# A change to a kernel

A Trainium2 kernel in raw Bass. Each change is traced through the code before it is run; then its result is given, and at the end why.

## The inputs

From the reference program:

~~~python
D_MODEL = 1024
BATCH = 1
SEQ = 256
DEPTH = 1
DEC_BATCH = 8
DEC_SEQ = 8
PAST_LEN = 2048
PAGE_SIZE = 128
GLA_HEADS = 4
GLA_DK = D_MODEL // 8
GLA_DV = D_MODEL // 4
GLA_KEY = GLA_HEADS * GLA_DK
GLA_VAL = GLA_HEADS * GLA_DV
GATE_RANK = 16
GATE_NORMALIZER = 16.0
GLA_CHUNK = 64
RMS_EPS = 1e-6
POOL_GROUPS = 4
POOL_WIDTH = D_MODEL // 2
POOL_GC = POOL_WIDTH // POOL_GROUPS
POOL_WINDOWS = (2, 4, 8, 16)
POOL_WMAX = 16
POOL_BUF = POOL_WMAX - 1
N_EXPERTS = 32
TOP_K = 4
D_FF = D_MODEL
SWIGLU_LIMIT = 7.0
GLU_ALPHA = 1.702
MOE_BLOCK = 128
LN_EPS = 1e-5
DEEPNORM_ALPHA = (2.0 * DEPTH) ** 0.25
DEEPNORM_BETA = (8.0 * DEPTH) ** -0.25
IN_SIZES = (GLA_KEY, GLA_KEY, GLA_VAL, GATE_RANK, GLA_VAL, POOL_WIDTH, D_MODEL, D_MODEL)
N_IN = sum(IN_SIZES)
kernel_name = 'gla_pool_gated_moe_deepnorm_step'
~~~

The reference program's inputs, by name, type and shape:

~~~text
x_prompt: float32 [1, 256, 1024]
x_sample: float32 [8, 8, 1024]
state_gla: float32 [1, 8, 4, 128, 256]
state_pool: float32 [1, 8, 15, 512]
w_in: float32 [1, 1024, 5648]
w_gk2: float32 [1, 16, 512]
b_gk: float32 [1, 512]
gla_norm_w: float32 [1, 256]
w_branch_gla: float32 [1, 1024, 1024]
w_pool_grp: float32 [1, 4, 128, 128]
pool_scale: float32 [1, 512]
w_branch_pool: float32 [1, 512, 1024]
b_gates: float32 [1, 2048]
w_out: float32 [1, 1024, 1024]
ln1_g: float32 [1, 1024]
ln1_b: float32 [1, 1024]
w_router: float32 [1, 1024, 32]
b_router: float32 [1, 32]
w_gu: float32 [1, 32, 1024, 2048]
b_gu: float32 [1, 32, 2048]
w_down: float32 [1, 32, 1024, 1024]
b_down: float32 [1, 32, 1024]
ln2_g: float32 [1, 1024]
ln2_b: float32 [1, 1024]
~~~

## The kernel

This version passes the check below. Parts that the changes do not touch are left out, as marked.

~~~python
from contextlib import ExitStack
import concourse.bass as bass
from concourse import mybir
D = 1024
KC = D // 128
NP, B, L = 256, 8, 8
NS = B * L
NT = NP + NS
HEADS, DK, DV = 4, 128, 256
C = 64
PBUF = 15
NE, TOPK = 32, 4
CAP = 64
PASSES = NT // CAP
RANKS = 24
# ... lines 16 to 18 left out
TILES = [(0, 128), (128, 128), (256, 64)]
ORDER = (2, 0, 1)
RING = 8
HIGH = 8
XLOW = 10
MORE = 4
MORE_AT = 12
SLOTS = (MORE_AT + MORE) // 2
UNIT = 2048
WIDE = 2 * UNIT
PAIR = 2 * WIDE
# ... lines 30 to 37 left out
UP_UNITS, DOWN_UNITS = KC // 2, KC // 4
EXP_UNITS = UP_UNITS + DOWN_UNITS
# ... lines 40 to 65 left out
PERIOD = 4
CST = {}
# ... lines 68 to 70 left out
    CST[_name] = (NCST, _n)
# ... lines 72 to 77 left out
        at, n = CST[name]
# ... lines 79 to 95 left out
    lists = np.stack([ids, (ids // NE) * CAP])
    return c, starts.reshape(128, HEADS * NT), lists.reshape(1, -1)
NID = NE * (PASSES - 1)
# ... lines 99 to 118 left out
CONST = 26624
BGU = CONST + NCST
COLS = BGU + 512
# ... lines 122 to 124 left out
MISC = DEC + 48
ARENA = MISC + 48
# ... lines 127 to 132 left out
RES = 3840
# ... lines 134 to 137 left out
SLOT_T = 8376
WS = 8696
LOW1 = 8704
SG = 9728
HIGH_H = VR
LOW2 = KLT
MX = 14336
RT = 14344
ACTT = 14848
LISTS = ACTT
U1 = 15360
BDR = 15872
GWT = 16896
# ... lines 151 to 160 stand in the diff
    ALU = mybir.AluOpType
    ACT = mybir.ActivationFunctionType
    ds = bass.ds
    with ExitStack() as ctx:
        def sem(name):
            return ctx.enter_context(nc.semaphore(name))
        f32r = mybir.dt.float32r
        with nc.sbuf_tensor("under_x", [128, G], f32), nc.sbuf_tensor("x_alone", [128, KC * NT], f32) as x_alone:
            pass
        with nc.sbuf_tensor("arena_r", [128, ARENA], f32r) as ar_r, \
                nc.sbuf_tensor("ring_r", [128, MORE_AT, UNIT], f32r) as ring_r:
            pass
        ar = ctx.enter_context(nc.sbuf_tensor("arena", [128, ARENA], f32))
        ring = ctx.enter_context(nc.sbuf_tensor("ring", [128, MORE_AT, UNIT], f32))
        with nc.sbuf_tensor("alone_r", [128, WIDE], f32r) as alone_r:
            pass
        alone = ctx.enter_context(nc.sbuf_tensor("alone", [128, WIDE], f32))
        top_idx = ctx.enter_context(nc.sbuf_tensor("top_idx", [128, 8], u32))
        later = ctx.enter_context(nc.sbuf_tensor("later", [1, 2, RANKS], i32))
        n_later = ctx.enter_context(nc.sbuf_tensor("n_later", [1, 8], i32))
        ps = [ctx.enter_context(nc.psum_tensor(f"bank{i}", [128, 512], f32)) for i in range(8)]
        def reg(at, n, *dims, p=128, p0=0):
            v = ar[p0:p0 + p, at:at + n]
            if len(dims) == 1:
                v = v.rearrange("p (a b) -> p a b", a=dims[0])
            if len(dims) == 2:
                v = v.rearrange("p (a b c) -> p a b c", a=dims[0], b=dims[1])
            return v
# ... lines 189 to 191 left out
        ident = cst("ident")
# ... lines 193 to 234 left out
        wr_rows = reg(FOLD + 320, 2 * NE, 2)
        oh1 = reg(OH1, 128)
# ... lines 237 to 244 stand in the diff
        lrt = ar[0:16, KE + 640:KE + 960]
        x_raw = x_alone[:, :].rearrange("p (c t) -> p c t", c=KC)
        bdn_rows = ar[0:3 * NE, BDR:BDR + D]
# ... lines 248 to 251 left out
        cols = reg(COLS, 42)
# ... lines 253 to 261 left out
        actt = reg(ACTT, 512, KC)
        g1 = reg(G1, 512, KC)
        u1 = reg(U1, 512, KC)
        sg = reg(SG, 512, KC)
        hg = reg(G1, 512)
        hu = reg(U1, 512)
        res_parts = (ar_r[:, RES:RES + D], ar_r[:, BDR:BDR + D])
        slot_t = (ar_r[:, SLOT_T:SLOT_T + NT], ar_r[:, GWT:GWT + NT])
        slot_w = reg(WS, 2)
# ... lines 271 to 277 left out
        lists = ar[0:1, LISTS:LISTS + 2 * NID]
# ... lines 279 to 281 left out
        rstd = reg(MISC + 14, 1)
        eps_rms = reg(MISC + 16, 1)
        eps_ln = reg(MISC + 17, 1)
        idxf = reg(MISC + 22, 8)
# ... lines 286 to 298 stand in the diff
        alone_in = sem("alone_in")
        idle_ready = sem("idle_ready")
# ... lines 301 to 309 left out
        ln2_in = sem("ln2_in")
# ... lines 311 to 313 left out
        y_stored = sem("y_stored")
# ... lines 315 to 362 left out
        gwt_ready = sem("gwt_ready")
        lists_ready = sem("lists_ready")
# ... lines 365 to 372 stand in the diff
        later_done = sem("later_done")
        held_again = sem("held_again")
        var_last = sem("var_last")
        std_last = sem("std_last")
        seeded = sem("seeded")
        shift_last = sem("shift_last")
        whitened = sem("whitened")
        gained = sem("gained")
        y_gained = sem("y_gained")
        y_final_0 = sem("y_final_0")
# ... lines 383 to 402 left out
        up_used = sem("up_used")
        down_used = sem("down_used")
# ... lines 405 to 407 left out
        gate_ready = sem("gate_ready")
        swish_ready = sem("swish_ready")
        act_ready = sem("act_ready")
        res_ready = sem("res_ready")
        pieces = sem("pieces")
        added = sem("added")
        blk = sem("blk_step")
# ... lines 415 to 458 left out
        POSITIONS = [XLOW, MORE_AT, MORE_AT + 2, 0, 2, 4, 6, HIGH]
        FIRST_UNITS = [(1, None), (2, None), (0, ("gb", 7)), (3, LAST[MIX_UNITS[-7]]), (4, LAST[MIX_UNITS[-5]]),
# ... lines 461 to 467 stand in the diff
            if pos < 0:
                return alone[:, :]
            s = POSITIONS[pos]
            if s < MORE_AT:
                return ring[:, s:s + 2, :].rearrange("p s n -> p (s n)")
            return reg(MORE_SLOTS + (s - MORE_AT) * UNIT, WIDE)
# ... lines 474 to 483 left out
        def landed(n, m=None):
            if n == LONE:
                return alone_in, 16
            s, value = LANDED[n]
            return filled[s], value if m is None else m * (16 * PERIOD * EXP_UNITS // SLOTS) + value
        def landed_later(pos, b):
            s = POSITIONS[pos]
            return filled[s], b * 16 + 16 * (FILLS[s] + 1)
        def by_chunk(view, t):
            if t == 0:
# ... lines 494 to 501 stand in the diff
            for i in range(2):
                sp.dma_start(x_raw[:, 4 * i:4 * i + 4, :],
                             x_t[:, 4 * i * NT:4 * (i + 1) * NT].rearrange("p (c t) -> p c t", t=NT)).then_inc(x_in[i], 16)
            for n, (kind, i) in enumerate(MIX_UNITS):
                if n == 2:
                    sp.dma_start(wlr, w_lr.rearrange("p (c n) -> p c n", n=16)).then_inc(small_in, 16)
# ... lines 508 to 511 left out
                if n == 0:
                    sp.dma_start(ring[:, 0, 0:UNIT // 2], w_mix[0, :, 0:UNIT // 2]).then_inc(first_half_in, 16)
                    sp.dma_start(ring[:, 0, UNIT // 2:], w_mix[0, :, UNIT // 2:]).then_inc(filled[0], 16)
                else:
                    sp.dma_start(ring[:, n % RING, :], w_mix[n, :, :]).then_inc(filled[n % RING], 16)
                if n == 2 * RING:
                    sp.wait_ge(*full(("v", 3, 2)))
# ... lines 519 to 534 stand in the diff
                       else reg(MORE_SLOTS + (s - MORE_AT) * UNIT, PAIR))
                sp.dma_start(dst, (w_gu if is_up else w_down)[ds(e, 1), j // 2, :, :].rearrange("e p n -> p (e n)"))\
                    .then_inc(filled[s], 16)
            def wait_used(n, m=None):
                was_up, e, j = unit_at(n)
                count = e * (UP_UNITS if was_up else DOWN_UNITS) + j + 1
                if m is not None:
                    count = m * (PERIOD * (UP_UNITS if was_up else DOWN_UNITS)) + count
                sp.wait_ge(up_used if was_up else down_used, count)
# ... lines 544 to 550 stand in the diff
                load_pair(is_up, e if m is None else m * PERIOD + e, j, place(n))
            sp.wait_ge(stored_s, 16 * HEADS)
            sp.wait_ge(stored_p, 16 * HEADS)
            sp.wait_ge(po_ready, 5)
            sp.wait_ge(stored, 16 * 2)
            sp.wait_ge(late_in, 16 * (3 + B))
# ... lines 557 to 562 left out
            with sp.Fori(0, (NE - 3) // PERIOD) as loop:
                m = sp.snap(loop)
                for n in range(FIRST_PAIR, FIRST_PAIR + PERIOD * EXP_UNITS, 2):
# ... lines 566 to 573 stand in the diff
                with sp.Fori(0, count) as b:
                    e = sp.value_load(later[0:1, 1, ds(b, 1)], min_val=0, max_val=NE - 1)
# ... lines 576 to 588 stand in the diff
        @block.gpsimd
        def _(pool):
            pool.wait_ge(filled[1], 16)
            pool.dma_start(starts, c_starts).then_inc(starts_in, 16)
            pool.wait_ge(filled[3], 16)
# ... lines 594 to 618 left out
            for t, (t0, n) in enumerate(TILES):
                src = x_p[0, t0:t0 + n, :] if t < 2 else x_s.rearrange("b s d -> (b s) d")
                pool.dma_start(xr[0:n, t, :], src).then_inc(x_again, 16)
            pool.wait_ge(*full(("grp", 3)))
            pool.dma_start(ln1[0], ln1_g[0:1, :].broadcast_to([128, D])).then_inc(ln1_in, 16)
            pool.dma_start(ln1[1], ln1_b[0:1, :].broadcast_to([128, D])).then_inc(ln1_in, 16)
            pool.wait_ge(*full(("lg", 1)))
# ... lines 626 to 635 stand in the diff
            pool.wait_ge(y_gained, 1)
            nc.gpsimd.tensor_tensor(first, first, ln2[1][:, 0:512], ALU.add).then_inc(y_final_0, 1)
            pool.wait_ge(whitened, 2)
            nc.gpsimd.tensor_tensor(second, second, ln2[0][:, 512:], ALU.mult).then_inc(gained, 1)
            pool.wait_ge(stored, 16 * 2)
            pool.wait_ge(ln2_in, 32)
        @block.tensor
        def _(pe):
            mm = nc.tensor.matmul
# ... lines 645 to 652 left out
            def weights_times(kind, i, rhs, chunks=KC, per_unit=2, between=None):
# ... lines 654 to 657 left out
                f0 = (i % per_unit) * 128
# ... lines 659 to 964 left out
            def expert_up(where, block, gathers=None, between=(), after=(1, 3)):
                for j in range(UP_UNITS):
                    if gathers is not None and j % 2 == 0:
                        pe.wait_ge(xgt_ready, 2 * gathers - 1 + j // 2)
                    pos, landing = where(j)
                    pe.wait_ge(*landing)
                    w = slot_view(pos).rearrange("p (c n) -> p c n", c=2)
                    for c in range(2):
                        for i in range(2):
                            for side in range(2):
                                last = mm(ex[i][side * CAP:(side + 1) * CAP, :],
                                          xgt[:, 2 * j + c, block * CAP:(block + 1) * CAP],
                                          w[:, c, i * D + side * 512:i * D + (side + 1) * 512],
                                          start=j == 0 and c == 0, stop=j == UP_UNITS - 1 and c == 1)
                    last.then_inc(up_used, 1)
                    if between and j in after:
                        between[after.index(j)]()
            def turn_up(idx):
                pe.wait_ge(hg_ready, idx + 1)
                for c in range(4):
                    nc.tensor.transpose(ex[2][:, c * 128:(c + 1) * 128], hg[:, c * 128:(c + 1) * 128], ident)
                pe.wait_ge(hu_ready, idx + 1)
# ... lines 987 to 1003 stand in the diff
                    if j == 0 and between is not None:
                        between()
            def units(is_up, e, m=None):
                def where(j):
                    n = UNIT_SEQ[(is_up, e, j)]
                    return place(n), landed(n, m)
                return where
            def scatter(pair, of_quad, blocks, part):
                pe.wait_ge(res_ready, blocks)
                pe.wait_ge(slot_ready, pair + 1)
                for i in range(3 * part, 3 * part + 3):
                    t, half = i // 2, i % 2
                    t0 = (0, 128, NT - 128)[t]
# ... lines 1017 to 1029 left out
            def down_bias(part):
# ... lines 1031 to 1034 left out
                for i in range(3 * part, 3 * part + 3):
                    t0 = (0, 128, NT - 128)[i // 2]
                    f0 = i % 2 * 512
                    if i >= 3:
# ... lines 1039 to 1051 stand in the diff
                turn_up(e)
                expert_up(units(True, 4 * q + 1, m), 1,
                          between=[turn_weights, lambda: down_bias(0)] if first else [lambda: scatter(2 * quad - 1, 1, e, 0), lambda: scatter(2 * quad - 1, 1, e, 1)])
# ... lines 1055 to 1062 left out
                else:
                    pe.wait_ge(added, 12 * quad - 2)
                    expert_down(e, units(False, 4 * q, m), between=lambda: turn_slots(0))
                turn_up(e + 1)
                def gather_rest():
                    gather_half(1, 1)
# ... lines 1069 to 1074 stand in the diff
                pe.wait_ge(slot_ready, 2 * quad + 1)
                expert_down(e + 1, units(False, 4 * q + 1, m), between=lambda: turn_slots(1))
            def second_pair(q, m=None):
                quad = q if m is None else m + q
# ... lines 1079 to 1081 left out
                expert_up(units(True, 4 * q + 3, m), 3,
                          between=[lambda: scatter(2 * quad, 0, e, 0), lambda: scatter(2 * quad, 0, e, 1)])
# ... lines 1084 to 1093 left out
                expert_down(e + 1, units(False, 4 * q + 3, m))
            def final_pair():
# ... lines 1096 to 1123 stand in the diff
            pe.wait_ge(h_ready, 6)
            last_gather(1)
# ... lines 1126 to 1140 left out
            count = pe.value_load(n_later[0:1, 0:1], min_val=0, max_val=RANKS)
            with pe.If(count > 0):
                pe.sem_inc(pieces, 6)
                with pe.Fori(0, count) as loop:
# ... lines 1145 to 1149 left out
                    expert_up(lambda j: (LATER_AT + j, landed_later(LATER_AT + j, b)), 0, gathers=b + NE // 4 + 2)
                    turn_up(b + NE)
                    expert_down(b + NE, lambda j: (LATER_AT + UP_UNITS + j, landed_later(LATER_AT + UP_UNITS + j, b)))
# ... lines 1153 to 1159 stand in the diff
            steps = [0]
            def link(ins):
                steps[0] += 1
                ins.then_inc(act_step, 1)
                act.wait_ge(act_step, steps[0])
# ... lines 1165 to 1322 left out
            def keep_half(pair, half, count):
                s0 = pair * 128
                act.wait_ge(gathered, 2 * count - 1 + half)
                A(xgt[:, 4 * half:4 * half + 4, s0:s0 + 128], ex[6 + half][:, :].rearrange("p (c s) -> p c s", s=128),
                  ACT.Copy).then_inc(xgt_ready, 1)
            def keep_four(half, count):
                act.wait_ge(gathered, 2 * count - 1 + half)
                for i in range(2):
# ... lines 1331 to 1341 stand in the diff
                    act.wait_ge(act_ready, idx)
                act.wait_ge(up_used, (idx + 1) * UP_UNITS)
                A(hg, ex[0][:, :], ACT.Copy).then_inc(hg_ready, 1)
            def swish(idx):
                act.wait_ge(gate_ready, idx + 1)
                A(sg[:, :, :], g1[:, :, :], ACT.Sigmoid, scale=GLU_ALPHA).then_inc(swish_ready, 1)
            def keep_output(idx, pair, half, count):
                act.wait_ge(slot_ready, count)
                act.wait_ge(down_used, (idx + 1) * DOWN_UNITS)
                p0 = half * CAP
# ... lines 1352 to 1355 left out
            def quad_of_blocks(quad, first=False, last=False):
# ... lines 1357 to 1362 left out
                    keep_half(1, 1, 2)
                keep_slots(0, quad * 2 + 1, (e, e + 1))
# ... lines 1365 to 1391 stand in the diff
                    keep_four(1, quad + 3)
                    swish(e + 3)
# ... lines 1394 to 1404 left out
            with act.Fori(1, NE // 4 - 1) as quad:
                quad_of_blocks(act.snap(quad))
            quad_of_blocks(NE // 4 - 1, last=True)
# ... lines 1408 to 1414 stand in the diff
                    e = act.value_load(later[0:1, 1, ds(b, 1)], min_val=0, max_val=NE - 1)
                    keep_pair(0, b + NE // 4 + 2)
                    keep_slots(0, b + NE // 2 + 1, (e,))
# ... lines 1418 to 1426 stand in the diff
                for half in range(2):
                    A(y[:, 0, half * 512:(half + 1) * 512], held[0][half][:, :], ACT.Identity,
                      scale=rstd2[:, 0:1], bias=shift).then_inc(whitened, 1)
        @block.vector
        def _(dve):
            V = nc.vector
            steps = [0]
            def link(ins):
                steps[0] += 1
                ins.then_inc(dve_step, 1)
                dve.wait_ge(dve_step, steps[0])
# ... lines 1438 to 1525 left out
            for h in range(HEADS):
# ... lines 1527 to 1556 left out
                for b in range(B):
                    name = ("kvs", h, b // 2)
                    ins = V.scalar_tensor_tensor(ss_st[h % 2][:, b, :], ss_st[h % 2][:, b, :], dec[:, h, 4 + b:5 + b],
# ... lines 1560 to 1639 left out
            for i in range(8):
                dve.wait_ge(*full(("bb", i)))
                ins = V.tensor_tensor(gb[:, i, :], gb[:, i, :], bank(("bb", i))[:, 0:NT], ALU.mult)
# ... lines 1643 to 1766 left out
            for half in range(2):
                part = hrow[:, 1, half * 512:(half + 1) * 512]
# ... lines 1769 to 1778 left out
            def make_later(col):
                return V.tensor_tensor(onehot[:, 0, :, 0:CAP], cst("iota64").unsqueeze(1).broadcast_to([128, 3, CAP]),
                                       rank[:, :, ds(col, 1)].broadcast_to([128, 3, CAP]), ALU.is_equal)
            def keep_up(idx):
                if not (isinstance(idx, int) and idx == 0):
# ... lines 1784 to 1790 stand in the diff
                    V.tensor_tensor(dst.rearrange("p (h c) s -> p h c s", h=2),
                                    ex[2 + i][:, :].rearrange("p (c h s) -> p h c s", h=2, s=CAP),
                                    bias.broadcast_to([128, 2, 4, CAP]), ALU.add).then_inc(blk, 1)
                dve.wait_ge(blk, base + 1)
                V.tensor_scalar(g1[:, :, :], g1[:, :, :], LIMIT, None, ALU.min).then_inc(gate_ready, 1)
                dve.wait_ge(blk, base + 2)
                V.tensor_scalar(u1[:, :, :], u1[:, :, :], LIMIT, -LIMIT, ALU.min, ALU.max).then_inc(blk, 1)
                dve.wait_ge(blk, base + 3)
                dve.wait_ge(gate_ready, idx + 1)
# ... lines 1800 to 1808 stand in the diff
                    n = TILES[t][1]
                    dve.wait_ge(pieces, pair * 6 + i + 1)
                    piece = y[0:n, t, half * 512:(half + 1) * 512]
                    V.tensor_tensor(piece, piece, ex[5 + i % 3][128 - n:, :], ALU.add).then_inc(added, 1)
            def low_output(idx, pair, half):
                dve.wait_ge(res_high, idx + 1)
                p0 = half * CAP
                for side in range(2):
                    f0 = side * 512
# ... lines 1818 to 1835 left out
            def quad_of_blocks(quad, first=False, last=False):
# ... lines 1837 to 1854 left out
                if not last:
                    dve.wait_ge(slots_turned, quad * 2 + 2)
                    make_onehot(e + 4, 0)
                    make_onehot(e + 6, 1).then_inc(onehot_ready, 1)
                add_pieces(quad * 2, 0)
                keep_up(e + 3)
# ... lines 1861 to 1875 stand in the diff
            for p in range(1, PASSES):
                last = V.tensor_scalar(rank[:, :, p * NE:(p + 1) * NE], rank[:, :, 0:NE], -float(CAP * p), None, ALU.add)
# ... lines 1878 to 1920 left out
            for r in range(RANKS // 8):
                src = found[:, (r % 2) * NID:(r % 2 + 1) * NID]
                dst = found[:, (1 - r % 2) * NID:(2 - r % 2) * NID]
# ... lines 1924 to 1926 left out
            link(V.tensor_copy(later[0:1, 0, :], top24))
            V.tensor_scalar(later[0:1, 1, :], later[0:1, 0, :], NE - 1, None, ALU.bitwise_and).then_inc(lists_ready, 1)
# ... lines 1929 to 1936 stand in the diff
                quad_of_blocks(dve.snap(quad))
            quad_of_blocks(NE // 4 - 1, last=True)
# ... lines 1939 to 1949 stand in the diff
                    V.memset(part[CAP:, :].bitcast(f32), 0.0)
                with dve.Fori(0, count) as loop:
# ... lines 1952 to 1958 left out
                    low_output(b + NE, 0, 0)
                    add_pieces(b + NE // 2, 0)
# ... lines 1961 to 2005 stand in the diff
def laid_out(given):
    import numpy as np
# ... lines 2008 to 2013 left out
    units = []
# ... lines 2015 to 2021 left out
    laid = [chunks(u) for u in units]
    laid[0] = laid[0].reshape(128, KC, 2, 128).swapaxes(1, 2).reshape(128, UNIT)
    a["w_mix"] = np.stack(laid)
# ... lines 2025 to 2030 stand in the diff
                           a["ln1_g"][0], a["ln1_b"][0]]).reshape(42, 128).T
    a["cols"] = np.concatenate([c_cols, bgu, vecs,
                                np.broadcast_to(a["b_router"][0], (128, NE))], axis=1)
    return a
def kernel(**inputs):
    import numpy as _np
    import concourse.bacc as _bacc
    from concourse import mybir as _mybir
    from concourse.bass_utils import run_bass_kernel_spmd as _run
# ... lines 2040 to 2046 stand in the diff
    for i, shape in enumerate(OUTPUTS):
# ... lines 2048 to 2051 left out
~~~

## The check

Each version is built for the chip and then run in the instruction-level simulator with its race detector on. The run must end, and the outputs must be finite and agree with the reference within bounds. A version can fail by a data race, a semaphore race, a deadlock, NaN or inf, wrong values, a read of memory that it has not written, or a refusal by the build. The simulator fills memory that was never written with NaN and refuses most reads of bytes that still belong to an earlier tile.

## Change 1, to the kernel above

~~~diff
--- before.py
+++ after.py
@@ -151,10 +151,10 @@
 GWR = 17216
 LOW0 = 17408
 MORE_SLOTS = 18432
-LN2 = MORE_SLOTS
+SAMPLE_T = MX + 184
 def build(nc, x_p, x_s, state_gla, state_pool, w_gk2, w_grp,
           ln1_g, ln1_b, w_router, w_gu, w_down, b_down, ln2_g, ln2_b, x_t, w_mix, w_lr,
-          c_cols, c_starts, c_lists, y_p, y_s, ngp, npp, ngs, nps):
+          c_cols, c_starts, c_lists, w_last, y_p, y_s, ngp, npp, ngs, nps):
     f32 = mybir.dt.float32
     i32 = mybir.dt.int32
     u32 = mybir.dt.uint32
@@ -237,8 +237,8 @@
         pool_out_p = ar[0:PBUF, SP + 1024:SP + 1536]
         pool_out_s = ar[0:NS, SS:SS + 512]
         ln1 = (reg(KR, D), reg(BB, D))
-        ln2 = (reg(LN2, D), reg(LN2 + D, D))
-        LN2_FREE = (NE - 1) * UP_UNITS + 3
+        ln2 = (alone[:, 0:D], alone[:, D:2 * D])
+        ln2_both = (alone[:, 2 * D:2 * D + 512], alone[:, 2 * D + 512:3 * D])
         LATER_AT = SLOTS - EXP_UNITS
         wlr = reg(KE, KC * 16, KC)
         wgk2 = ar[0:16, KE + 128:KE + 640]
@@ -286,13 +286,13 @@
         sm = reg(MISC + 30, 3 * TOPK, 3)
         rsum = reg(MISC + 42, 3)
         rstd2 = reg(MISC + 45, 3)
-        lower = reg(MX, 128)
+        sample_t = ar_r[:, SAMPLE_T:SAMPLE_T + 3 * NS]
         st_last = reg(MX + 128, 36, 3, 2)
         mv_last = reg(MX + 164, 6, 3)
         shift = reg(MX + 170, 1)
         top24 = ar[0:1, LISTS + 4 * NID:LISTS + 4 * NID + RANKS]
         low = ar[0:1, LISTS + 4 * NID + RANKS:LISTS + 4 * NID + 2 * RANKS]
-        filled = [sem(f"slot{i}_filled") for i in range(MORE_AT + MORE)]
+        filled = {i: sem(f"slot{i}_filled") for i in [*range(RING), *range(RING, MORE_AT + MORE, 2)]}
         bank_full = [sem(f"bank{i}_full") for i in range(8)]
         bank_free = [sem(f"bank{i}_free") for i in range(8)]
         x_in = [sem(f"x_in{i}") for i in range(2)]
@@ -365,8 +365,12 @@
         yb_full = sem("yb_full")
         yb_used = sem("yb_used")
         y_final = sem("y_final")
-        tail_in = sem("tail_in")
-        lower_ready = sem("lower_ready")
+        tail_in = [sem(f"tail_in{i}") for i in range(2)]
+        sides_zero = sem("sides_zero")
+        ln2_spread = sem("ln2_spread")
+        ln2_kept = sem("ln2_kept")
+        ln2_packed = sem("ln2_packed")
+        last_down = sem("last_down")
         out_high = sem("out_high")
         out_ready = sem("out_ready")
         last_pieces = sem("last_pieces")
@@ -461,7 +465,7 @@
                        (7, LAST[("bb", 1)]), (5, LAST[MIX_UNITS[-3]]), (6, LAST[MIX_UNITS[-1]])]
         MIX_FILLS = [len(range(s, NMIX, RING)) if s < RING else 0 for s in range(MORE_AT + MORE)]
         FIRST_PAIR = LONE + SLOTS + 2
-        LAST_PAIR = NE * EXP_UNITS - 4
+        LAST_PAIR = NE * EXP_UNITS - 8
         def place(n):
             return -1 if n == LONE else (n - (n > LONE)) % SLOTS
         def slot_view(pos):
@@ -494,8 +498,10 @@
                 return view[:, :, 0:NP].rearrange("p h (c i) -> p h c i", i=C)
             return view[:, :, NP:NT].rearrange("p h (c i) -> p h c i", i=L)
         ex = [ps[(i + EX0) % 8] for i in range(8)]
-        held = [(ex[5], ex[6]), (ex[7], ex[0]), (ex[1], ex[3])]
-        ROWS = [slice(0, 128), slice(0, 128), slice(NS, 128)]
+        held = [(ex[5], ex[6]), (ex[7], ex[0])]
+        both = ex[1]
+        HELD = [(ex[5][:, :], 128, 0, 0), (ex[6][:, :], 128, 0, 1), (ex[7][:, :], 128, 1, 0), (ex[0][:, :], 128, 1, 1),
+                (both[0:NS, :], NS, 2, 0), (both[NS:, :], NS, 2, 1)]
         block = ctx.enter_context(nc.Block())
         @block.sync
         def _(sp):
@@ -519,16 +525,12 @@
                     is_up, e, j = unit_at(LONE)
                     sp.dma_start(slot_view(-1), (w_gu if is_up else w_down)[e, j // 2, :, j % 2 * WIDE:(j % 2 + 1) * WIDE])\
                         .then_inc(alone_in, 16)
-            def load_unit(is_up, e, j, pos, halves=False):
+            def load_unit(is_up, e, j, pos):
                 signal = alone_in if pos < 0 else filled[POSITIONS[pos]]
                 dst = slot_view(pos)
                 src = (w_gu if is_up else w_down)[ds(e, 1), j // 2, :, j % 2 * WIDE:(j % 2 + 1) * WIDE]\
                     .rearrange("e p n -> p (e n)")
-                if halves:
-                    sp.dma_start(dst[:, 0:UNIT], src[:, 0:UNIT]).then_inc(signal, 16)
-                    sp.dma_start(dst[:, UNIT:], src[:, UNIT:]).then_inc(tail_in, 16)
-                else:
-                    sp.dma_start(dst, src).then_inc(signal, 16)
+                sp.dma_start(dst, src).then_inc(signal, 16)
             def load_pair(is_up, e, j, pos):
                 s = POSITIONS[pos]
                 dst = (ring[:, s:s + 4, :].rearrange("p s n -> p (s n)") if s < MORE_AT
@@ -544,7 +546,7 @@
             def next_unit(n):
                 wait_used(n - SLOTS - (n - SLOTS <= LONE))
                 is_up, e, j = unit_at(n)
-                load_unit(is_up, e, j, place(n), halves=n == NE * EXP_UNITS - 1)
+                load_unit(is_up, e, j, place(n))
             def next_pair(n, m=None):
                 wait_used(n + 1 - SLOTS, m)
                 is_up, e, j = unit_at(n)
@@ -566,8 +568,15 @@
                     next_pair(n, m)
             for n in range(FIRST_PAIR + (NE - 3) // PERIOD * PERIOD * EXP_UNITS, LAST_PAIR + 2, 2):
                 next_pair(n)
-            for n in range(LAST_PAIR + 2, NE * EXP_UNITS):
+            for n in range(LAST_PAIR + 2, NE * EXP_UNITS - 2):
                 next_unit(n)
+            for half in range(2):
+                n = NE * EXP_UNITS - 2 + half
+                wait_used(n - SLOTS)
+                dst = slot_view(place(n))
+                sp.dma_start(dst[:, 0:UNIT], w_last[:, 2 * half * UNIT:(2 * half + 1) * UNIT])\
+                    .then_inc(filled[POSITIONS[place(n)]], 16)
+                sp.dma_start(dst[:, UNIT:], w_last[:, (2 * half + 1) * UNIT:(2 * half + 2) * UNIT]).then_inc(tail_in[half], 16)
             sp.wait_ge(lists_ready, 1)
             count = sp.value_load(n_later[0:1, 0:1], min_val=0, max_val=RANKS)
             with sp.If(count > 0):
@@ -576,13 +585,14 @@
                     sp.wait_ge(down_used, b * DOWN_UNITS + NE * DOWN_UNITS)
                     for j in range(EXP_UNITS):
                         load_unit(j < UP_UNITS, e, j if j < UP_UNITS else j - UP_UNITS, LATER_AT + j)
-            for t, half, done, count in ((0, 0, y_final_0, 1), (1, 0, y_final, 1), (1, 1, y_final, 2),
-                                         (0, 1, y_final_0, 2), (2, 0, y_final, 3), (2, 1, y_final, 4)):
-                t0, n = TILES[t]
+            for t, half, done, count in ((0, 0, y_final_0, 1), (1, 0, y_final, 1), (1, 1, y_final, 2), (0, 1, y_final_0, 2)):
                 f0 = half * 512
-                dst = y_p[0, t0:t0 + n, :] if t < 2 else y_s.rearrange("b s d -> (b s) d")
                 sp.wait_ge(done, count)
-                sp.dma_start(dst[:, f0:f0 + 512], y[ROWS[t], t, f0:f0 + 512]).then_inc(y_stored, 16)
+                sp.dma_start(y_p[0, t * 128:(t + 1) * 128, f0:f0 + 512], y[:, t, f0:f0 + 512]).then_inc(y_stored, 16)
+            sp.wait_ge(y_final, 3)
+            for half in range(2):
+                sp.dma_start(y_s.rearrange("b s d -> (b s) d")[:, half * 512:(half + 1) * 512],
+                             y[half * NS:(half + 1) * NS, 2, 0:512]).then_inc(y_stored, 16)
             sp.wait_ge(y_stored, 16 * 6)
             sp.wait_ge(stored_s, 16 * 4)
             sp.wait_ge(stored_p, 16 * 4)
@@ -626,10 +636,12 @@
             pool.dma_start(lists, c_lists).then_inc(late_in, 16)
             for i in range(3):
                 pool.dma_start(bdn_rows[i * NE:(i + 1) * NE, :], b_down[0, :, :]).then_inc(bdn_in, 16)
-            pool.wait_ge(up_used, LN2_FREE)
-            pool.dma_start(ln2[0], ln2_g[0:1, :].broadcast_to([128, D])).then_inc(ln2_in, 16)
-            pool.dma_start(ln2[1], ln2_b[0:1, :].broadcast_to([128, D])).then_inc(ln2_in, 16)
-            pool.wait_ge(ln2_in, 32)
+            pool.dma_start(y[NS:NS + 1, 2, :], ln2_g[0:1, :]).then_inc(ln2_in, 16)
+            pool.dma_start(y[NS + 32:NS + 33, 2, :], ln2_b[0:1, :]).then_inc(ln2_in, 16)
+            pool.wait_ge(ln2_kept, 4)
+            for i in range(2):
+                nc.gpsimd.tensor_copy(ln2_both[i][0:NS, :], ln2[i][0:NS, 0:512])
+                nc.gpsimd.tensor_copy(ln2_both[i][NS:, :], ln2[i][NS:, 512:]).then_inc(ln2_packed, 1)
             first, second = y[:, 0, 0:512], y[:, 0, 512:]
             pool.wait_ge(whitened, 1)
             nc.gpsimd.tensor_tensor(first, first, ln2[0][:, 0:512], ALU.mult).then_inc(y_gained, 1)
@@ -987,17 +999,15 @@
                 for c in range(4):
                     last = nc.tensor.transpose(ex[3][:, c * 128:(c + 1) * 128], hu[:, c * 128:(c + 1) * 128], ident)
                 last.then_inc(turned, 1)
-            def expert_down(idx, where, between=None, out=ex[4], halves=False):
+            def expert_down(idx, where, between=None):
                 pe.wait_ge(act_ready, idx + 1)
                 for j in range(DOWN_UNITS):
                     pos, landing = where(j)
                     pe.wait_ge(*landing)
                     w = slot_view(pos).rearrange("p (c n) -> p c n", c=4)
                     for c in range(4):
-                        if halves and j == DOWN_UNITS - 1 and c == 2:
-                            pe.wait_ge(tail_in, 16)
                         for side in range(2):
-                            last = mm(out[side * CAP:(side + 1) * CAP, :], actt[:, 4 * j + c, :],
+                            last = mm(ex[4][side * CAP:(side + 1) * CAP, :], actt[:, 4 * j + c, :],
                                       w[:, c, side * 512:(side + 1) * 512], start=j == 0 and c == 0,
                                       stop=j == DOWN_UNITS - 1 and c == 3)
                     last.then_inc(down_used, 1)
@@ -1039,13 +1049,47 @@
                         pe.wait_ge(yb_used, i - 2)
                     mm(ex[5 + i % 3][:, :], gwt[:, t0:t0 + 128], bdn_parts[:, f0:f0 + 512],
                        start=True, stop=True).then_inc(yb_full, 1)
-            def hold_output(pieces_held, stop):
-                for i in pieces_held:
-                    t, half = i // 2, i % 2
-                    n = TILES[t][1]
-                    last = mm(held[t][half][:, :], ident if t < 2 else lower[0:NS, :], y[0:n, t, half * 512:(half + 1) * 512],
-                              start=True, stop=stop)
+            def spread_row(i):
+                p0 = NS + 32 * i
+                if i == 0:
+                    pe.wait_ge(ln2_in, 32)
+                    pe.wait_ge(added, 12 * (NE // PERIOD - 1))
+                else:
+                    pe.wait_ge(ln2_kept, 2)
+                for half in range(2):
+                    at = CONST + CST["ones"][0]
+                    mm(ex[6 + half][:, :], ar[p0:p0 + 1, at:at + 128], y[p0:p0 + 1, 2, half * 512:(half + 1) * 512],
+                       start=True, stop=True).then_inc(ln2_spread, 1)
+            def hold_output():
+                for out, n, t, half in HELD:
+                    last = mm(out, ident[0:n, 0:n], y[0:n, t, half * 512:(half + 1) * 512], start=True, stop=True)
                 return last
+            def down_by_columns(j):
+                half, part = divmod(j, 2)
+                n = NE * EXP_UNITS - 2 + half
+                if part:
+                    pe.wait_ge(tail_in[half], 16)
+                else:
+                    pe.wait_ge(*landed(n))
+                w = slot_view(place(n))[:, part * UNIT:(part + 1) * UNIT].rearrange("p (c n) -> p c n", c=4)
+                for c in range(4):
+                    for side in range(2):
+                        last = mm(ex[2 + half][side * CAP:(side + 1) * CAP, 0:256], g1[:, 4 * part + c, :],
+                                  w[:, c, side * 256:(side + 1) * 256], start=part == 0 and c == 0, stop=part == 1 and c == 3)
+                if part:
+                    last.then_inc(last_down, 1)
+                    pe.wait_ge(last_down, half + 1)
+                    pe.sem_inc(down_used, 1)
+            def last_scatter(half):
+                for a, done in ((0, out_high), (1, out_ready)):
+                    pe.wait_ge(done, 2 * half + 2)
+                    for t in range(3):
+                        bank_t = held[t][half] if t < 2 else both
+                        w = slot_t[1][:, t * 128:(t + 1) * 128] if t < 2 else sample_t[:, (1 - half) * NS:(1 - half) * NS + 128]
+                        last = mm(bank_t[:, :], w, res_parts[a][:, half * 512:(half + 1) * 512],
+                                  start=False, stop=a == 1, skip_group_check=True)
+                        if a == 1 and (t < 2 or half == 1):
+                            last.then_inc(last_pieces, 1)
             def first_pair(q, m=None, first=False):
                 quad = q if m is None else m + q
                 e = 4 * quad
@@ -1069,6 +1113,8 @@
                     turn_slots(0)
                 if first:
                     expert_up(units(True, 2), 2, gathers=2, between=[gather_rest], after=(1,))
+                elif m is None:
+                    expert_up(units(True, 4 * q + 2), 2, between=[lambda: spread_row(0), lambda: spread_row(1)], after=(0, 2))
                 else:
                     expert_up(units(True, 4 * q + 2, m), 2)
                 pe.wait_ge(res_ready, e + 1)
@@ -1096,28 +1142,20 @@
                 pair, e = NE // 2 - 1, NE - 2
                 turn_up(e)
                 pe.wait_ge(slot_ready, pair + 1)
+                pe.wait_ge(ln2_kept, 4)
                 expert_up(units(True, e + 1), 3, between=[lambda: scatter(pair - 1, 0, e, 0), lambda: scatter(pair - 1, 0, e, 1)], after=(1, 2))
                 pe.wait_ge(act_ready, e + 1)
                 turn_up(e + 1)
-                def hold_one():
-                    pe.wait_ge(added, 6 * pair)
-                    pe.wait_ge(lower_ready, 1)
-                    pe.wait_ge(gate_ready, e + 2)
-                    pe.wait_ge(blk, 4 * e + 6)
-                    hold_output(range(5, 6), True)
-                expert_down(e, units(False, e), between=hold_one)
-                expert_down(e + 1, units(False, e + 1), out=ex[2], halves=True)
+                expert_down(e, units(False, e))
+                pe.wait_ge(act_ready, e + 2)
+                for j in range(3):
+                    down_by_columns(j)
                 pe.wait_ge(res_ready, e + 1)
-                pe.wait_ge(seeded, 5)
-                for half in range(2):
-                    for a, done in ((0, out_high), (1, out_ready)):
-                        pe.wait_ge(done, half + 1)
-                        for t in range(3):
-                            t0 = (0, 128, NT - 128)[t]
-                            last = mm(held[t][half][:, :], slot_t[1][:, t0:t0 + 128], res_parts[a][:, half * 512:(half + 1) * 512],
-                                      start=False, stop=a == 1, skip_group_check=True)
-                            if a == 1:
-                                last.then_inc(last_pieces, 1)
+                pe.wait_ge(seeded, 6)
+                pe.wait_ge(sides_zero, 1)
+                down_by_columns(3)
+                last_scatter(0)
+                last_scatter(1)
             pe.wait_ge(oh1_ready, 1)
             pe.wait_ge(h_ready, 5)
             last_gather(0)
@@ -1153,7 +1191,7 @@
                     scatter(b + NE // 2, 0, b + NE + 1, 0)
                     scatter(b + NE // 2, 0, b + NE + 1, 1)
                 pe.wait_ge(later_done, 1)
-                hold_output(range(6), True).then_inc(held_again, 1)
+                hold_output().then_inc(held_again, 1)
         @block.scalar
         def _(act):
             A = nc.scalar.activation
@@ -1331,11 +1369,14 @@
                     c0 = 4 * half + 2 * i
                     last = A(xgt[:, c0:c0 + 2, :], ex[6 + i][:, :].rearrange("p (c s) -> p c s", s=256), ACT.Copy)
                 last.then_inc(xgt_ready, 1)
-            def keep_slots(pair, count, experts):
+            def keep_slots(pair, count, experts, last=False):
                 act.wait_ge(slots_turned, count)
                 for half, e in enumerate(experts):
                     p0 = half * CAP
                     A(slot_w[p0:p0 + CAP, pair:pair + 1], ex[5][p0:p0 + CAP, ds(NT + e, 1)], ACT.Copy)
+                if last:
+                    act.wait_ge(sides_zero, 1)
+                    A(sample_t[:, NS:2 * NS], ex[5][:, NP:NT], ACT.Copy)
                 A(slot_t[pair], ex[5][:, 0:NT], ACT.Copy).then_inc(slot_ready, 1)
             def keep_gate(idx):
                 if not (isinstance(idx, int) and idx == 0):
@@ -1365,27 +1406,32 @@
                 keep_output(e, 0, 0, quad * 2 + 1)
                 if not first:
                     swish(e + 1)
+                if last:
+                    for i in range(4):
+                        act.wait_ge(ln2_spread, i + 1)
+                        A(alone[:, i * 512:(i + 1) * 512], ex[6 + i % 2][:, :], ACT.Copy).then_inc(ln2_kept, 1)
                 keep_gate(e + 2)
-                keep_slots(1, quad * 2 + 2, (e + 2, e + 3))
+                keep_slots(1, quad * 2 + 2, (e + 2, e + 3), last)
                 keep_output(e + 1, 0, 1, quad * 2 + 1)
                 swish(e + 2)
                 keep_gate(e + 3)
                 if last:
                     act.wait_ge(added, 6 * (NE // 2 - 1))
-                    for i in range(5):
-                        t, half = i // 2, i % 2
-                        n = TILES[t][1]
+                    for i, (out, n, t, half) in enumerate(HELD):
                         if i == 3:
                             act.wait_ge(hg_ready, NE)
                         elif i == 4:
                             act.wait_ge(hu_ready, NE)
-                        A(held[t][half][ROWS[t], :], y[0:n, t, half * 512:(half + 1) * 512], ACT.Copy).then_inc(seeded, 1)
+                        A(out, y[0:n, t, half * 512:(half + 1) * 512], ACT.Copy).then_inc(seeded, 1)
                     swish(e + 3)
                     keep_output(e + 2, 1, 0, quad * 2 + 2)
-                    act.wait_ge(down_used, NE * DOWN_UNITS)
-                    for side in range(2):
-                        A(res_parts[0][CAP:, side * 512:(side + 1) * 512], ex[2][side * CAP:(side + 1) * CAP, :],
-                          ACT.Copy, scale=slot_w[CAP:, 1:2]).then_inc(out_high, 1)
+                    A(rstd, eps_ln, ACT.Sqrt)
+                    for half in range(2):
+                        act.wait_ge(last_down, half + 1)
+                        for side in range(2):
+                            f0 = half * 512 + side * 256
+                            A(res_parts[0][CAP:, f0:f0 + 256], ex[2 + half][side * CAP:(side + 1) * CAP, 0:256],
+                              ACT.Copy, scale=slot_w[CAP:, 1:2]).then_inc(out_high, 1)
                 else:
                     keep_four(0, quad + 3)
                     keep_output(e + 2, 1, 0, quad * 2 + 2)
@@ -1408,7 +1454,7 @@
             act.wait_ge(lists_ready, 1)
             count = act.value_load(n_later[0:1, 0:1], min_val=0, max_val=RANKS)
             with act.If(count > 0):
-                act.wait_ge(out_ready, 2)
+                act.wait_ge(out_ready, 4)
                 act.sem_inc(res_high, 1)
                 with act.Fori(0, count) as loop:
                     b = act.snap(loop)
@@ -1418,9 +1464,9 @@
                     keep_gate(b + NE)
                     swish(b + NE)
                     keep_output(b + NE, 0, 0, b + NE // 2 + 1)
-            for t, rows in enumerate(ROWS):
+            for t in range(3):
                 act.wait_ge(var_last, t + 1)
-                A(rstd2[rows, t:t + 1], mv_last[rows, t, 1:2], ACT.Sqrt, bias=eps_ln[rows]).then_inc(std_last, 1)
+                A(rstd2[:, t:t + 1], mv_last[:, t, 1:2], ACT.Sqrt, bias=eps_ln).then_inc(std_last, 1)
                 if t != 1:
                     continue
                 act.wait_ge(shift_last, 1)
@@ -1784,7 +1830,7 @@
                     dve.wait_ge(act_ready, idx)
                 dve.wait_ge(up_used, (idx + 1) * UP_UNITS)
                 V.tensor_copy(hu, ex[1][:, :]).then_inc(hu_ready, 1)
-            def gated(idx, e, base, actt_read=None):
+            def gated(idx, e, base, out=actt):
                 dve.wait_ge(turned, idx + 1)
                 for i, dst in ((0, g1), (1, u1)):
                     bias = bgu[:, 8 * i:8 * i + 8, ds(e, 1)].rearrange("p (h c) a -> p h c a", h=2)
@@ -1800,9 +1846,7 @@
                 V.scalar_tensor_tensor(u1[:, :, :], u1[:, :, :], 1.0, g1[:, :, :], ALU.add, ALU.mult).then_inc(blk, 1)
                 dve.wait_ge(blk, base + 4)
                 dve.wait_ge(swish_ready, idx + 1)
-                if actt_read is not None:
-                    dve.wait_ge(down_used, actt_read)
-                V.tensor_tensor(actt[:, :, :], u1[:, :, :], sg[:, :, :], ALU.mult).then_inc(act_ready, 1)
+                V.tensor_tensor(out[:, :, :], u1[:, :, :], sg[:, :, :], ALU.mult).then_inc(act_ready, 1)
             def add_pieces(pair, part):
                 for i in range(3 * part, 3 * part + 3):
                     t, half = i // 2, i % 2
@@ -1861,15 +1905,17 @@
                 add_pieces(quad * 2, 1)
                 if not last:
                     low_output(e + 2, 1, 0)
-                gated(e + 3, e + 3, e * 4 + 12, actt_read=(e + 3) * DOWN_UNITS if last else None)
+                gated(e + 3, e + 3, e * 4 + 12, out=g1 if last else actt)
                 if last:
                     low_output(e + 2, 1, 0)
-                    for side in range(2):
-                        f0 = side * 512
-                        dve.wait_ge(out_high, side + 1)
-                        V.scalar_tensor_tensor(res_parts[1][CAP:, f0:f0 + 512], ex[2][side * CAP:(side + 1) * CAP, :],
-                                               slot_w[CAP:, 1:2], res_parts[0][CAP:, f0:f0 + 512],
-                                               ALU.mult, ALU.subtract).then_inc(out_ready, 1)
+                    for half in range(2):
+                        for side in range(2):
+                            f0 = half * 512 + side * 256
+                            dve.wait_ge(out_high, 2 * half + side + 1)
+                            V.scalar_tensor_tensor(res_parts[1][CAP:, f0:f0 + 256],
+                                                   ex[2 + half][side * CAP:(side + 1) * CAP, 0:256],
+                                                   slot_w[CAP:, 1:2], res_parts[0][CAP:, f0:f0 + 256],
+                                                   ALU.mult, ALU.subtract).then_inc(out_ready, 1)
                 else:
                     keep_up(e + 4)
                     low_output(e + 3, 1, 1)
@@ -1929,8 +1975,7 @@
             dve.wait_ge(lists_ready, 1)
             dve.sem_inc(freed(("cnt",)), 1)
             make_onehot(2, 1).then_inc(onehot_ready, 1)
-            V.memset(lower[0:NS, 0:NS], 0.0)
-            V.tensor_copy(lower[0:NS, NS:], ident[0:NS, 0:NS]).then_inc(lower_ready, 1)
+            V.memset(sample_t.bitcast(f32), 0.0).then_inc(sides_zero, 1)
             keep_up(0)
             quad_of_blocks(0, first=True)
             with dve.Fori(1, NE // 4 - 1) as quad:
@@ -1939,11 +1984,9 @@
             count = dve.value_load(n_later[0:1, 0:1], min_val=0, max_val=RANKS)
             with dve.If(count > 0):
                 dve.wait_ge(slots_turned, NE // 2)
-                dve.wait_ge(last_pieces, 6)
-                for i in range(6):
-                    t, half = i // 2, i % 2
-                    n = TILES[t][1]
-                    V.tensor_copy(y[0:n, t, half * 512:(half + 1) * 512], held[t][half][ROWS[t], :]).then_inc(added, 1)
+                dve.wait_ge(last_pieces, 5)
+                for out, n, t, half in HELD:
+                    V.tensor_copy(y[0:n, t, half * 512:(half + 1) * 512], out).then_inc(added, 1)
                 dve.sem_inc(res_ready, 1)
                 V.memset(onehot[:, 0, :, CAP:].bitcast(f32), 0.0)
                 for part in res_parts:
@@ -1961,45 +2004,44 @@
                     add_pieces(b + NE // 2, 1)
                 V.memset(res_parts[1][CAP:, 0:8].bitcast(f32), 0.0).then_inc(later_done, 1)
                 dve.wait_ge(held_again, 1)
-            dve.wait_ge(ln2_in, 32)
-            for t, rows in enumerate(ROWS):
-                dve.wait_ge(last_pieces, t + 1)
-                V.bn_stats(st_last[rows, t, 0, :], held[t][0][rows, :])
-            for t, rows in enumerate(ROWS):
-                dve.wait_ge(last_pieces, t + 4)
-                link(V.bn_stats(st_last[rows, t, 1, :], held[t][1][rows, :]))
-                V.bn_aggr(mv_last[rows, t, :], st_last[rows, t, :, :]).then_inc(var_last, 1)
-                if t == 1:
-                    dve.wait_ge(var_last, 1)
-                    dve.wait_ge(std_last, 1)
-                    link(V.reciprocal(rstd2[:, 0:1], rstd2[:, 0:1]))
-                    V.scalar_tensor_tensor(shift, mv_last[:, 0, 0:1], -1.0, rstd2[:, 0:1], ALU.mult, ALU.mult)\
-                        .then_inc(shift_last, 1)
+            for half in range(2):
+                for t in range(2):
+                    dve.wait_ge(last_pieces, 2 * half + t + 1)
+                    stat = V.bn_stats(st_last[:, t, half, :], held[t][half][:, :])
+                    if half:
+                        link(stat)
+                        V.bn_aggr(mv_last[:, t, :], st_last[:, t, :, :]).then_inc(var_last, 1)
+            dve.wait_ge(var_last, 1)
+            dve.wait_ge(std_last, 1)
+            link(V.reciprocal(rstd2[:, 0:1], rstd2[:, 0:1]))
+            V.scalar_tensor_tensor(shift, mv_last[:, 0, 0:1], -1.0, rstd2[:, 0:1], ALU.mult, ALU.mult)\
+                .then_inc(shift_last, 1)
+            dve.wait_ge(last_pieces, 5)
+            link(V.bn_stats(st_last[:, 2, 0, :], both[:, :]))
+            V.tensor_copy(st_last[0:NS, 2, 1, :], st_last[NS:, 2, 0, :])
+            link(V.tensor_copy(st_last[NS:, 2, 1, :], st_last[0:NS, 2, 0, :]))
+            V.bn_aggr(mv_last[:, 2, :], st_last[:, 2, :, :]).then_inc(var_last, 1)
             def over(t, half):
                 f0 = half * 512
-                rows = ROWS[t]
-                return V.scalar_tensor_tensor(y[rows, t, f0:f0 + 512], held[t][half][rows, :], mv_last[rows, t, 0:1],
-                                              ln2[0][rows, f0:f0 + 512], ALU.subtract, ALU.mult)
-            def finished(t):
-                rows = ROWS[t]
-                for half in range(2):
-                    f0 = half * 512
-                    V.scalar_tensor_tensor(y[rows, t, f0:f0 + 512], y[rows, t, f0:f0 + 512], rstd2[rows, t:t + 1],
-                                           ln2[1][rows, f0:f0 + 512], ALU.mult, ALU.add).then_inc(y_final, 1)
+                src, gain = (held[t][half], ln2[0][:, f0:f0 + 512]) if t < 2 else (both, ln2_both[0])
+                return V.scalar_tensor_tensor(y[:, t, f0:f0 + 512], src[:, :], mv_last[:, t, 0:1], gain, ALU.subtract, ALU.mult)
+            def finished(t, half):
+                f0 = half * 512
+                V.scalar_tensor_tensor(y[:, t, f0:f0 + 512], y[:, t, f0:f0 + 512], rstd2[:, t:t + 1],
+                                       ln2[1][:, f0:f0 + 512] if t < 2 else ln2_both[1], ALU.mult, ALU.add).then_inc(y_final, 1)
+            dve.wait_ge(ln2_packed, 2)
             dve.wait_ge(var_last, 2)
             over(1, 0)
             over(1, 1)
             dve.wait_ge(var_last, 3)
-            over(2, 0)
-            last = over(2, 1)
-            link(last)
+            link(over(2, 0))
             dve.wait_ge(std_last, 3)
-            V.reciprocal(rstd2[:, 1:2], rstd2[:, 1:2])
-            link(V.reciprocal(rstd2[ROWS[2], 2:3], rstd2[ROWS[2], 2:3]))
-            finished(1)
+            link(V.reciprocal(rstd2[:, 1:3], rstd2[:, 1:3]))
+            finished(1, 0)
+            finished(1, 1)
             dve.wait_ge(gained, 1)
             V.tensor_tensor(y[:, 0, 512:], y[:, 0, 512:], ln2[1][:, 512:], ALU.add).then_inc(y_final_0, 1)
-            finished(2)
+            finished(2, 0)
 INPUTS = ["x_prompt", "x_sample", "state_gla", "state_pool", "w_gk2", "w_pool_grp",
           "ln1_g", "ln1_b", "w_router", "w_gu", "w_down", "b_down", "ln2_g", "ln2_b"]
 OUTPUTS = [(1, NP, D), (B, L, D), (1, 1, HEADS, DK, DV), (1, 1, PBUF, 512), (1, B, HEADS, DK, DV), (1, B, PBUF, 512)]
@@ -2025,6 +2067,7 @@
     a["w_lr"] = chunks(w_in[:, COL0["lr"]:COL0["lr"] + 16])
     a["w_gu"] = a["w_gu"].reshape(NE, UP_UNITS // 2, 4, 128, 2 * D).swapaxes(2, 3).reshape(NE, UP_UNITS // 2, 128, PAIR)
     a["w_down"] = a["w_down"].reshape(NE, DOWN_UNITS // 2, 8, 128, D).swapaxes(2, 3).reshape(NE, DOWN_UNITS // 2, 128, PAIR)
+    a["w_last"] = a["w_down"][NE - 1, 0].reshape(128, KC, 2, 512).swapaxes(1, 2).reshape(128, PAIR)
     c_cols, a["starts"], a["lists"] = constants()
     bgu = a["b_gu"][0].reshape(NE, 16, 128).transpose(2, 1, 0).reshape(128, 512)
     vecs = np.concatenate([a["b_gates"][0], a["b_gk"][0], a["gla_norm_w"][0], a["pool_scale"][0],
@@ -2040,7 +2083,7 @@
     nc = _bacc.Bacc("TRN2", target_bir_lowering=False, num_devices=1, dynamic_dma_scratch_size=2048)
     arrays, args = {}, []
     laid = laid_out(inputs)
-    named = [(n, _np.ascontiguousarray(laid[n])) for n in INPUTS + ["x_t", "w_mix", "w_lr", "cols", "starts", "lists"]]
+    named = [(n, _np.ascontiguousarray(laid[n])) for n in INPUTS + ["x_t", "w_mix", "w_lr", "cols", "starts", "lists", "w_last"]]
     for name, a in named:
         arrays[f"in_{name}"] = a
         args.append(nc.dram_tensor(f"in_{name}", a.shape, _mybir.dt.from_np(a.dtype), kind="ExternalInput").ap())
~~~

### Trace

1. Hunks in order.
- `SAMPLE_T = MX + 184`; new input `w_last`.
- `ln2`, `ln2_both` move into `alone[:, 0:3072]`.
- `sample_t` (192 f32r) replaces `lower`; `filled` keeps keys 0 to 7, 8, 10, 12, 14.
- New semaphores `tail_in[2]`, `sides_zero`, `ln2_spread/kept/packed`, `last_down`.
- `LAST_PAIR` 188 becomes 184.
- `held` is ex5, ex6, ex7, ex0; `both` is ex1.
- SP: units 190 and 191 come from `w_last`; new `y_s` stores.
- Pool: ln2 rows into `y` partitions 64 and 96; four packing copies.
- PE: `spread_row`, `hold_output`, `down_by_columns`, `last_scatter`; `hold_one` removed.
- ACT: `sample_t` copy, ln2 copies, six seeds, a dummy Sqrt, output from ex2/ex3.
- DVE: `gated(out=g1)`, memset, new statistics and finish.
- Host: layout of `w_last`.

2. SP loads. All `POSITIONS` (10, 12, 14, 0, 2, 4, 6, 8) are keys of `filled`. The loop ends at `FIRST_PAIR + 168`, and singles start at 186, so nothing loads twice if `FIRST_PAIR <= 18`. `LONE`, `LANDED` and `FILLS` are in lines left out. With n > `LONE`, 190 takes position 5 (slot 4) and 191 position 6 (slot 6), each after `wait_used(n - SLOTS)`. Each DMA part has its own semaphore, and PE waits `landed(n)` for part 0 and `tail_in[half], 16` for part 1.

3. Layout. `w_down[31, 0]` is (chunk 8, column 1024); the swap gives (half, chunk, 512). Part p of half h holds chunks 4p..4p+3, matched by `g1[:, 4 * part + c, :]`. Side s yields columns `half*512 + s*256`, which is ACT's `f0`. The indices agree.

4. `spread_row`. The call site of `first_pair` is left out; ACT and DVE peel only quads 0 and 7. For quad 7, scatter(13) brings `added` to 6·14 = 84, the value awaited. Does anything still read ex6/ex7? Pieces i = 4, 5 of pair 13 are increments 83 and 84, so the wait covers them. Row 0 gives `ln2_spread` 1, 2; ACT copies, `ln2_kept` 1, 2; row 1 waits `ln2_kept, 2` before overwriting; `final_pair` waits `ln2_kept, 4` before scatter(14). Cycle? ACT reaches the copies after `keep_output(28)` and `swish(29)`, which need `down_used` 58 and `turn_up(29)`, both issued on PE before `expert_up(30)`. No cycle forms.

5. Operand legality there. Both operands start at partition 64 (row 0) or 96 (row 1), the output at PSUM partition 0. The Trainium skill, "TensorE: Matmul & The Clock Gate", allows tile positions 0/32/64/96 when they match the operands' start partitions, which holds. The two row tiles write the same banks, but `ln2_kept, 2` separates them. `y` rows 64 and 96 are written by the Pool DMAs and read after `ln2_in, 32`. Whether any earlier user touches rows 64:128 of tile 2 is in lines left out; every printed access before the finish uses `y[0:n]` with n = 64.

6. `alone`. 3072 of 4096 columns are used. Its weight unit was read by an early expert's matmuls, which precede the spread matmuls that ACT waits on. Later passes use positions 2 to 7, never -1. Pool reads `ln2` after `ln2_kept, 4`, and each copy keeps its partitions. Copies 2 and 4 increment `ln2_packed`; the Trainium skill, "GPSIMD Engine Reference", says an instruction completes only when all eight cores have signalled, and each core takes its share in turn, so `ln2_packed, 2` on DVE covers all four. That wait replaces the removed `ln2_in` wait.

7. `sample_t`. Columns MX+184..MX+376 lie above `shift` (MX+170) and below `ACTT` (MX+512). What `RT` (MX+8) holds is left out. The memset writes all 192 columns; ACT waits `sides_zero` before writing columns 64:128, and the following copy increments `slot_ready` to 16, awaited by `final_pair`. Half 0 takes columns 64:192 (slots, zeros) and fills rows 0:64; half 1 takes 0:128 (zeros, slots) and fills rows 64:128. This matches `HELD` entries 4 and 5.

8. Seeds and written-bits. `last_scatter` uses `start=False` on ACT-written banks. The Trainium skill, "PSUM — Partial Sum Buffer", says such a matmul adds only where the bit is set. The last starts on ex5/6/7 are scatter(14) pieces 3, 4, 5, whose t0 choice gives 128 rows (the matmul line itself is left out); ex0 and ex1 were written over all quadrants and 512 columns by `expert_up(31)`. Bits are set. Seeds wait `added` 90, `hg_ready` 32 (ex0) and `hu_ready` 32 (ex1, both halves). Six seeds give `seeded` 6.

9. Removed waits. `hold_one` took `added`, `gate_ready` and `blk` with it; of these, `gate_ready` and `blk` guarded ex3. Now ex2/ex3 are written after `act_ready, 32`, which DVE raises after `blk` base+1 and base+2, the reads of both banks. `actt_read` is gone because expert 31 writes `g1`, while `expert_down(30)` reads `actt`. Is `g1` free? PE's transposes of `hg` are covered by `turned`, ACT's sigmoid by `swish_ready, 32`. ex4 for expert 30 is covered by `res_ready` 30 in scatter(14).

10. `down_used`. Expert 30 brings 62. Each `sem_inc` follows `pe.wait_ge(last_down, half + 1)`, so 63 and 64 arrive after completion; SP's later loads wait 64 and so protect slots 4 and 6.

11. Output path. ACT reads ex2 after `last_down` 1 while PE writes ex3. DVE reads side 0 of a bank after `out_high` 1 (or 3) while ACT reads side 1, different quadrants. `last_scatter(h)` waits 2h+2 on both semaphores, totals 4. `last_pieces`: 1 (ex5), 2 (ex7), 3 (ex6), 4 (ex0), 5 (ex1). DVE waits `2*half + t + 1` for exactly these banks and 5 for `both`; within `last_scatter`, PE never returns to a signalled bank.

12. Statistics and finish. `link(bn_stats)` precedes the two swaps, which touch disjoint bytes, have one input each and end in a link before `bn_aggr`. Each row then aggregates both halves. Order: `var_last` 1, 2; `std_last` 1; `shift_last`; `var_last` 3; `std_last` 3. ACT's wait on `shift_last` is met before DVE needs `std_last` 3. ACT reads ex5/ex6, DVE ex1/ex7/ex0. `y_final` reaches 1, 2, 3; six stores give 96. The dummy Sqrt reads `eps_ln` and writes `rstd`, whose readers are left out.

13. Later passes. DVE copies six `HELD` pieces after `last_pieces, 5`, so `added` still rises by 6. `hold_output` starts ex1 twice in different quadrant pairs, with row tile 0 both times. ACT waits `out_ready, 4`, the new total.

14. Weighing. No printed line yields a race, cycle or wrong index. What stays open lies in lines left out: the fill counts after the `LAST_PAIR` move, earlier users of `y` rows 64/96 and of the `RT` area. The riskiest new access is the one-row matmul at partition 96 overwriting ex6/ex7, closed by `pe.wait_ge(ln2_kept, 2)` and by the allowed tile positions. The forecast is a pass.

Verdict before the run: it passes the check (chance of passing: 66 in 100).

### Result

The version failed with a data race.

~~~text
RaceCondition: Serialization hazard (Pool instruction with Q7 core 0 reading SBUF partitions 64-79 then Pool instruction with Q7 core 4 reading SBUF partitions 64-79): the earlier instruction is Pool instruction #45 and engine Pool is only synchronized with Pool instructions through #4 when the current instruction issues; two Q7 cores both reading, or both writing, the same 16 SBUF partitions at the same time can corrupt data and hang the Pool engine (seen on trn2 hardware). Make the Pool engine wait for the earlier instruction's completion before it issues the current one.
Earlier instruction:
I-437 :  PL TensorCopy out=[dt.float32@alone_set+264704:[[4096, 64], [1, 512]]] in=[dt.float32@alone_set+263680:[[4096, 64], [1, 512]]]  update:S[ln2_packed]++1
Current instruction:
I-439 :  PL TensorTensor wait:S[whitened]>=1 out=[dt.float32@arena_set:[[28050, 128], [1, 512]]] in=[dt.float32@arena_set:[[28050, 128], [1, 512]], dt.float32@alone_set:[[4096, 128], [1, 512]]] op=AluOpType.mult  update:S[y_gained]++1
~~~

## Trying a fix

The message pairs I-437, Pool #45, with I-439. In I-437, 264704 - 64 * 4096 = 2560 and 263680 - 262144 = 1536, so it is the copy into `ln2_both[1][NS:, :]`. Pool counts its cores from the operand's start partition: there core 0 serves partitions 64-79. The `first` multiply covers 128 partitions from 0, so core 4 serves them. `whitened` orders ACT before the multiply, not the copy, and step 6 considered `ln2_packed` only for DVE. Change 1 set this off with copies starting at `NS`. The multiply needs both upper copies complete; the i = 0 copy has the same slip. One wait for `ln2_packed` 2 covers both. The copies need no waits between them: upper and lower halves are disjoint, and repeats use the same core.

~~~diff
--- before.py
+++ after.py
@@ -643,4 +643,5 @@
                 nc.gpsimd.tensor_copy(ln2_both[i][0:NS, :], ln2[i][0:NS, 0:512])
                 nc.gpsimd.tensor_copy(ln2_both[i][NS:, :], ln2[i][NS:, 512:]).then_inc(ln2_packed, 1)
+            pool.wait_ge(ln2_packed, 2)
             first, second = y[:, 0, 0:512], y[:, 0, 512:]
             pool.wait_ge(whitened, 1)
~~~

Both increments of `ln2_packed` come from copies issued before the new wait, so it cannot deadlock, and count 2 is the total, the same that DVE awaits. The later Pool instructions printed all start at partition 0 over 128 partitions, so they keep one core mapping. The main risk is a fault hidden behind this one, in the DVE finish, the `y_s` stores or the values; the printed counts there agree, so a pass is likely. Chance of passing: 82 in 100.

The patched version passed the check.

The pass confirms that Pool's wait for `ln2_packed` 2 removes the hazard, and that no later fault stood behind it in this check; the patched version was not run on a chip. It cures the fault by waiting for completion and gives up only the overlap between the copies and the multiply. With no waits between the copies the check still passes, so none was needed there. No other printed place needs mending.

## Why change 1 failed

The deciding rule comes from the message: two Q7 cores must not both read, or both write, the same 16 partitions at once, even with disjoint bytes as here. Before the change, the printed Pool lines ahead of this multiply are DMAs and waits only. The message says that such a pair can corrupt data and hang the Pool engine, as seen on trn2 hardware.

The trace in hindsight. Step 6 went wrong. It closed the copies with "each copy keeps its partitions" and "each core takes its share in turn", then asked only whether DVE, the consumer, was ordered. It did not ask which core serves a partition when two operands start at different partitions, nor look at the copies' next neighbour on Pool. The page it cited warns that consecutive Pool instructions are no barrier between cores.

The printed code showed the gap: `ln2_packed` had no `pool.wait_ge`, and `whitened` is raised without depending on it. The same step's claim that `ln2_packed, 2` covers all four copies for DVE agrees with the run: the patched version keeps that count and passed.

Step 14 therefore ranked the wrong access as riskiest, and its "No printed line yields a race, cycle or wrong index" was false: both racing instructions and the wait between them are printed.

To carry over. When a change adds or moves a GpSimd compute instruction, compare it with the Pool compute instructions before and after it that touch any of the same partitions from a different start partition, and look for a Pool wait that covers the earlier one's completion, even where both only read and the bytes are disjoint.
